# A change to a kernel

A Trainium2 kernel in raw Bass. Each change is traced through the code before it is run; then its result is given, and at the end why.

## The inputs

From the reference program:

~~~python
D_MODEL = 2048
BATCH = 1
SEQ = 256
DEPTH = 1
N_META = 16
BLOCK_Q = 128
ROPE_THETA = 500000.0
EPS = 1e-6
N_DIFF_HEADS = 8
DIFF_HEAD_DIM = 64
DIFF_V_DIM = 2 * DIFF_HEAD_DIM
DIFF_ROT_DIM = DIFF_HEAD_DIM // 4
N_FOX_HEADS = 8
FOX_HEAD_DIM = 128
N_BRANCH = 2
DIFF_QK_W = N_DIFF_HEADS * 2 * DIFF_HEAD_DIM
DIFF_V_W = N_DIFF_HEADS * DIFF_V_DIM
FOX_W = N_FOX_HEADS * FOX_HEAD_DIM
W_IN_SPLITS = (DIFF_QK_W, DIFF_QK_W, DIFF_V_W, FOX_W, FOX_W, FOX_W, N_FOX_HEADS, D_MODEL, D_MODEL)
W_IN_COLS = sum(W_IN_SPLITS)
PEER_HEADS = 8
PEER_N_KEYS = 128
PEER_N_EXPERTS = PEER_N_KEYS * PEER_N_KEYS
PEER_KEY_DIM = 128
PEER_HALF = PEER_KEY_DIM // 2
PEER_TOPK = 16
PEER_CHUNK = 128
kernel_name = 'hybrid_diff_fox_peer_meta'
_drawn_inputs = setup_inputs
def setup_inputs(seed: int = 0) -> dict:
    key = jax.random.key(seed)
    ks = jax.random.split(key, 24)
    f32 = jnp.float32
    nrm = lambda k, shape, sc: jax.random.normal(k, shape, f32) * sc
    L_ = DEPTH
    return {
        'x': nrm(ks[0], (BATCH, SEQ, D_MODEL), 1.0),
        'meta_tokens': nrm(ks[1], (N_META, D_MODEL), 1.0),
        'norm_mix_g': 1.0 + nrm(ks[2], (L_, D_MODEL), 0.02),
        'w_in': nrm(ks[3], (L_, D_MODEL, W_IN_COLS), D_MODEL ** -0.5),
        'b_forget': 2.0 + nrm(ks[4], (L_, N_FOX_HEADS), 0.5),
        'b_gate': nrm(ks[5], (L_, N_BRANCH, D_MODEL), 0.02),
        'diff_q_norm_g': 1.0 + nrm(ks[6], (L_, DIFF_HEAD_DIM), 0.02),
        'diff_k_norm_g': 1.0 + nrm(ks[7], (L_, DIFF_HEAD_DIM), 0.02),
        'fox_q_norm_g': 1.0 + nrm(ks[8], (L_, FOX_HEAD_DIM), 0.02),
        'fox_k_norm_g': 1.0 + nrm(ks[9], (L_, FOX_HEAD_DIM), 0.02),
        'lambda_q1': nrm(ks[10], (L_, DIFF_HEAD_DIM), 0.1),
        'lambda_k1': nrm(ks[11], (L_, DIFF_HEAD_DIM), 0.1),
        'lambda_q2': nrm(ks[12], (L_, DIFF_HEAD_DIM), 0.1),
        'lambda_k2': nrm(ks[13], (L_, DIFF_HEAD_DIM), 0.1),
        'diff_subln_g': 1.0 + nrm(ks[14], (L_, DIFF_V_DIM), 0.02),
        'w_branch_diff': nrm(ks[15], (L_, DIFF_V_W, D_MODEL), DIFF_V_W ** -0.5),
        'w_branch_fox': nrm(ks[16], (L_, FOX_W, D_MODEL), FOX_W ** -0.5),
        'w_out': nrm(ks[17], (L_, D_MODEL, D_MODEL), D_MODEL ** -0.5),
        'norm_peer_g': 1.0 + nrm(ks[18], (L_, D_MODEL), 0.02),
        'peer_w_query': nrm(ks[19], (L_, D_MODEL, PEER_HEADS * PEER_KEY_DIM), D_MODEL ** -0.5),
        'peer_sub_keys': nrm(ks[20], (L_, PEER_HEADS, 2, PEER_N_KEYS, PEER_HALF), PEER_HALF ** -0.5),
        'peer_expert_u': nrm(ks[21], (L_, PEER_N_EXPERTS, D_MODEL), D_MODEL ** -0.5),
        'peer_expert_v': nrm(ks[22], (L_, PEER_N_EXPERTS, D_MODEL), PEER_HEADS ** -0.5),
    }
def setup_inputs(seed=0):
    import zlib
    import numpy as np
    out = dict(_drawn_inputs(seed))
    spreads = {}
    factors = {'b_gate': 5.61,
     'diff_q_norm_g': 3.004,
     'diff_k_norm_g': 3.153,
     'fox_q_norm_g': 17.527,
     'fox_k_norm_g': 18.597,
     'lambda_q1': 6.328,
     'diff_subln_g': 9.302,
     'norm_peer_g': 11.389}
    for name, (base, spread) in spreads.items():
        noise = np.random.default_rng([zlib.crc32(name.encode()), seed]).standard_normal(out[name].shape)
        drawn = base * np.exp(spread * noise) if base else spread * noise
        out[name] = __import__('jax').numpy.asarray(drawn.astype(out[name].dtype))
    for name, factor in factors.items():
        out[name] = (out[name] * factor).astype(out[name].dtype)
    return out
~~~

## The kernel

This version passes the check below. Parts that the changes do not touch are left out, as marked.

~~~python
import numpy as np
from contextlib import ExitStack
import concourse.bass as bass
from concourse import mybir
F32 = mybir.dt.float32
F32R = mybir.dt.float32r
U32 = mybir.dt.uint32
BF16 = mybir.dt.bfloat16
ACT = mybir.ActivationFunctionType
ALU = mybir.AluOpType
AX = mybir.AxisListType
ds = bass.ds
P = 128
D = 2048
KC = D // P
META = 16
T = 256
L = META + T
HEADS = 8
PER_HEAD = 10
NK = 128
# ... lines 22 to 30 left out
HALF = 1024
# ... lines 32 to 38 left out
F_U = F_QUERY + B_QUERY
F_V = F_U + B_U
BLOCKS = F_V + B_V
PIECES = [(0, 2), (2, 4), (4, 8), (8, 12), (12, 16)]
STARTS = {a: n for n, (a, b) in enumerate(PIECES)}
QK_AT = {"dq": (0, T), "dk": (T, L), "fq": (T + L, T), "fk": (2 * T + L, L)}
QK_W = 2 * (T + L)
# ... lines 46 to 53 stand in the diff
          ("g_sub", 1), ("b_forget", 1), ("lambdas", 256), ("w_forget", KC * HEADS), ("sub_keys", HEADS * NK)]
def columns(table):
    at, out = 0, {}
# ... lines 57 to 60 left out
def shape_constants():
    at, width = columns(CONSTS)
    c = np.zeros((P, width), np.float32)
    def put(name, v):
        a, w = at[name]
        c[:, a:a + w] = v
# ... lines 67 to 80 left out
    put("mean64", bd)
    put("mean128", 1.0 / 128)
    put("mean2048", 1.0 / 2048)
    put("ident", np.eye(P))
    dense = (np.arange(T) < TD).reshape(2, P).T
    put("token", np.where(dense, np.arange(T).reshape(2, P).T, 0))
    put("coef", np.stack([np.where(dense, NK * TD, 1), np.where(dense, TD, NK)], 2).reshape(P, 4))
# ... lines 88 to 94 stand in the diff
    shape[dim] = n
    return ap.broadcast_to(shape)
class Chain:
    def __init__(self, eng, sem):
        self.eng, self.sem, self.base, self.n = eng, sem, 0, 0
    def link(self, ins, before_max=False):
        self.n += 1
        ins.then_inc(self.sem, 1)
        self.eng.wait_ge(self.sem, self.base + self.n)
        if before_max:
            self.stand(self.n)
# ... lines 106 to 108 left out
    def enter(self, i, per_turn):
        self.start = self.base + self.n
        self.base, self.n, self.per_turn = self.start + i * per_turn, 0, per_turn
# ... lines 112 to 118 stand in the diff
        def sem(name):
            return ctx.enter_context(nc.semaphore(name))
        arena = sb("arena", NK * T)
# ... lines 122 to 126 left out
        psum = ctx.enter_context(nc.psum_tensor("psum", [P, 8 * 512], F32))
        def bank(b, a=0, w=512):
            return psum[:, b * 512 + a:b * 512 + a + w]
        class Region:
            def __init__(self, a, b):
                self.a, self.b, self.first = a, b, a
            def take(self, w):
                a = self.a
                self.a += w
                assert self.a <= self.b, (self.a, self.b)
                return arena[:, a:a + w]
            def again(self):
                return Region(self.first, self.b)
            def sub(self, w):
                a = self.a
                self.take(w)
                return Region(a, a + w)
        MID = NK * T // 2
# ... lines 145 to 151 left out
        r_low = low.sub(MID - low.a)
# ... lines 153 to 156 left out
        C = {n: c_sb[:, a:a + w] for n, (a, w) in c_at.items()}
# ... lines 158 to 165 left out
        fg = [w0.take(L) for _ in range(4)]
# ... lines 167 to 169 left out
        w1 = r_work.again()
        qk_raw = w1.take(QK_W)
        qk_sq = w1.take(QK_W)
        qk_std = w1.take(QK_W)
        qk = w1.take(QK_W)
# ... lines 175 to 189 stand in the diff
        merged = w2.take(KC * T).rearrange("p (k t) -> p k t", k=KC)
        h1T = w2.take(KC * T).rearrange("p (k t) -> p k t", k=KC)
        br = [w2.take(T) for _ in range(2)]
        h2 = merged
        rows = r_o.again().take(2 * D)
        w3 = r_gates.again()
# ... lines 196 to 229 left out
        acc = got[2]
# ... lines 231 to 290 left out
        loaded, x_loaded = sem("constants_loaded"), [sem(f"x_loaded{n}") for n in range(4)]
        first_loaded, params_loaded, sums_done = sem("first_constants_loaded"), sem("params_loaded"), sem("sums_done")
        wf_split, wf_rest = sem("forget_weights_hi"), sem("forget_weights_lo")
        sq_done, ms_done, std_done = sem("squares_done"), sem("mean_square_done"), sem("std_done")
# ... lines 295 to 306 stand in the diff
        rows_ps, rows_act, rows_out = sem("h1_rows_psum"), sem("h1_rows_in_sbuf"), sem("h1_rows_stored")
        sc_ready, sc_taken, best_ready, best_exp = (
# ... lines 309 to 328 left out
        def hi_half(act, base, k):
            s = k % 4
            act.wait_ge(landed[s], base * 4 + 16 * (k // 4 + 1))
            nc.scalar.activation(whi[:, s * HALF:(s + 1) * HALF], raw[:, s * HALF:(s + 1) * HALF],
                                 ACT.Copy).then_inc(hi_done, 1)
        def lo_half(dve, base, k):
            s = k % 4
            dve.wait_ge(hi_done, base + k + 1)
            nc.vector.tensor_tensor(wlo[:, k % 2 * HALF:(k % 2 + 1) * HALF], raw[:, s * HALF:(s + 1) * HALF],
                                    f(whi[:, s * HALF:(s + 1) * HALF]), ALU.subtract).then_inc(lo_done, 1)
        def hi_block(act, b):
            act.wait_ge(block_landed[b % 3], 16 * (b // 3 + (b % 3 == 2)))
            nc.scalar.activation(whi[:, b % 2 * D:(b % 2 + 1) * D], slots[b % 3], ACT.Copy).then_inc(hi_done, 2)
        def lo_block(dve, b):
# ... lines 343 to 345 left out
            if LO_SPLIT <= b < B_U:
                for z in range(2):
                    nc.vector.tensor_tensor(lows[b % 2][:, z], *(t[:, z] for t in halves), ALU.subtract).then_inc(lo_done, 1)
            else:
                nc.vector.tensor_tensor(lows[b % 2], *halves, ALU.subtract).then_inc(lo_done, 2)
        @block.sync
        def _(sp):
            for k in range(0, KC, 4):
                sp.dma_start(xT[:, k:k + 4, :].rearrange("p k t -> p (k t)"),
                             x_t[:, k * L:(k + 4) * L]).then_inc(x_loaded[k // 4], 16)
                if k == 0:
                    sp.dma_start(c_sb[:, 0:FIRST_CONSTS], consts[:, 0:FIRST_CONSTS]).then_inc(first_loaded, 16)
# ... lines 358 to 362 left out
            sp.dma_start(p_sb, params).then_inc(params_loaded, 16)
            for s in range(2, 4):
                load(s, s)
            sp.dma_start(c_sb[:, FIRST_CONSTS:], consts[:, FIRST_CONSTS:]).then_inc(loaded, 16)
# ... lines 367 to 392 left out
            for n in range(B_U + B_V - 3):
# ... lines 394 to 399 left out
                if c == 1:
                    sp.wait_ge(row_used, ROWS)
                    sp.dma_start(acc[TS:P, :], h1_rows[TS:P, D:2 * D]).then_inc(acc_in, 16)
# ... lines 403 to 409 left out
            sp.dma_start(h1_low, h1_rows[:, 0:D]).then_inc(rows_back[0], 16)
# ... lines 411 to 422 left out
        def _(pe):
            mm = nc.tensor.matmul
# ... lines 425 to 452 left out
            def pair_block(base, k, b_free, b, both, hi, split=None):
                pe.wait_ge(bank_free, b_free)
                first, second = {}, {}
                if split is not None:
                    first, second = ({a - c: split + n + 1 for n, (a, _) in enumerate(PIECES) if c <= a < c + 8}
# ... lines 458 to 460 left out
            def mul_block(base, k, b_free, acc, hi, lo, split=None):
                pe.wait_ge(bank_free, b_free)
                first, second = {}, {}
                if split is not None:
                    first, second = ({a - c: split + n + 1 for n, (a, b) in enumerate(PIECES) if c <= a < c + 8}
# ... lines 466 to 481 left out
            pe.wait_ge(loaded, 16)
            kv = ([xhi[:, k, :] for k in range(KC)], [xlo[:, k, :] for k in range(KC)])
            qg = ([x_both[:, k, :, META:L] for k in range(KC)], [xhi[:, k, META:L] for k in range(KC)])
            with pe.Fori(0, HEADS) as i:
                def piece(name, a=0, w=None):
                    at, n = QK_AT[name]
                    return qk[:, at + a:at + (n if w is None else a + w)]
# ... lines 489 to 491 left out
                for p in range(PER_HEAD):
# ... lines 493 to 497 left out
                    if p == 2:
                        pe.wait_ge(bank_free, i * PER_HEAD + 4)
                        pe.wait_ge(o_ready, i * 2 + 1)
                        mm(bank(2, 0, T), C["mean64"], sq("dq"), start=True, stop=True)
                        mm(bank(3, 0, L), C["mean64"], sq("dk"), start=True, stop=True).then_inc(head_ms, 1)
                    if p == 4:
                        pe.wait_ge(bank_free, i * PER_HEAD + 6)
                        mm(bank(2, T, T), C["mean128"], sq("fq"), start=True, stop=True)
# ... lines 506 to 546 stand in the diff
                        pe.wait_ge(pt_ready, i * 2 + j + 1)
                        pe.wait_ge(o_ready, i * 2 + j + 1)
                        pe.wait_ge(v_ready, i * 2 + j + 1)
# ... lines 550 to 557 stand in the diff
                pe.wait_ge(bank_free, i * 2 + (F_BRANCH + q + 1))
                base = i * 4 + 2 * F_BRANCH
                pair_half(base, 2 * q, 2 + q % 2, both[0:8], hi[0:8], True, True, split[0])
# ... lines 561 to 580 left out
                    last = nc.tensor.transpose(bank(at, (k - first) * P, P), h1T[:, k, b * P:(b + 1) * P], C["ident"])
# ... lines 582 to 608 left out
                        last = nc.tensor.transpose(bank(4, k * P, P), x_twice[:, k].rearrange("p r t -> p (r t)"), C["ident"])
# ... lines 610 to 634 left out
            def value_block(base, c, first, last_one=False):
                q = c % 2
                hi_w = whi[:, q * D:(q + 1) * D]
                def part(b, j, at, weights, low_part, begin, end):
                    for n in range(2):
                        src = lows[q][:, j, n * 512:(n + 1) * 512] if low_part else hi_w[:, (2 * j + n) * 512:(2 * j + n + 1) * 512]
# ... lines 641 to 662 left out
                for j in range(2):
                    part(0, j, psum, Whi[q][:, 0:P], True, False, True).then_inc(half_done, 1)
# ... lines 665 to 672 left out
        def _(act):
# ... lines 674 to 683 left out
            A(rstd0, bank(7, 0, L), ACT.Sqrt, bias=eps).then_inc(std_done, 1)
            act.wait_ge(params_loaded, 16)
            A(wf_hi, C["w_forget"], ACT.Copy).then_inc(wf_split, 1)
# ... lines 687 to 689 left out
            for a, b in PIECES:
                act.wait_ge(normed, b)
                A(xhi[:, a:b, :], hn[:, a:b, :], ACT.Copy).then_inc(split_hi, 1)
# ... lines 693 to 696 left out
            A(z8, psum[0:HEADS, 6 * 512:6 * 512 + L], ACT.Identity, bias=C["b_forget"][0:HEADS, :]).then_inc(forget_z, 1)
            act.wait_ge(lam_dots, 1)
            A(scal[:, 4:6], scal[:, 2:4], ACT.Exp).then_inc(lam_exp, 1)
            act.wait_ge(forget_abs, 1)
            ch.link(A(fg[2][0:HEADS, :], fg[1][0:HEADS, :], ACT.Exp))
            A(fg[3][0:HEADS, :], fg[2][0:HEADS, :], ACT.Ln, bias=C["one"][0:HEADS, 0:1]).then_inc(forget_e, 1)
            act.wait_ge(padding_set, 1)
            with act.Fori(0, HEADS) as i:
                names = ["dq", "dk", "fq", "fk"]
                for p in range(PER_HEAD):
# ... lines 707 to 711 left out
                    if p in (0, 2):
                        at, n = QK_AT[names[p]]
                        A(qk_raw[:, at:at + n], bank(p % 2, T, T), ACT.Copy).then_inc(low_copied, 1)
# ... lines 715 to 718 left out
                    elif p < 6:
                        A(vT[p - 4], bank(p % 2, 0, L), ACT.Copy).then_inc(bank_free, 1)
                    else:
                        g = i * 4 + (p - 6)
                        A(gates[:, ds(g, 1), :].rearrange("p a t -> p (a t)"), bank(p % 2, T, T), ACT.Identity,
                          bias=C["b_gate"][:, ds(g, 1)]).then_inc(low_copied, 1)
                    if p == 9:
                        act.wait_ge(o_ms, i + 1)
                        A(o_std, bank(7, 0, T), ACT.Sqrt, bias=eps).then_inc(o_std_done, 1)
# ... lines 728 to 730 left out
                    if p in PAIRS:
                        act.wait_ge(low_added, i * len(PAIRS) + (PAIRS.index(p) + 1))
                        if p < 4:
                            at, n = QK_AT[names[p]]
# ... lines 735 to 746 stand in the diff
                            last = A(rope_a[a:a + 32, :], qk[b:b + 32, 0:T + L], ACT.Copy)
                        last.then_inc(rot_done, 1)
                    if p in (2, 4):
                        q, k = (("dq", "dk"), ("fq", "fk"))[p // 2 - 1]
                        act.wait_ge(head_ms, i * 2 + p // 2)
                        at, n = QK_AT[q]
                        A(qk_std[:, at:at + n], bank(2, 0 if p == 2 else T, T), ACT.Sqrt, bias=eps)
                        at, n = QK_AT[k]
                        A(qk_std[:, at:at + n], bank(3 if p == 2 else 4, 0, L), ACT.Sqrt,
                          bias=eps).then_inc(head_std, 1)
# ... lines 757 to 764 stand in the diff
                                s = prob[c][:, n * KEYS[0]:n * KEYS[0] + keys]
                                last = A(s, s, ACT.Exp, scale=-1.0, bias=neg_max[:, 2 * c + n:2 * c + n + 1],
                                         accum_out=zsum[:, 2 * c + n:2 * c + n + 1])
                            last.then_inc(exped, 1)
                    if p in (8, 9):
# ... lines 770 to 773 left out
                        A(oT[:, ds(i, 1), j, :].rearrange("p a t -> p (a t)"), bank(2, j * T, T),
                          ACT.Copy).then_inc(o_ready, 1)
            act.wait_ge(o_ready, 2 * HEADS + 1)
            for a, b in PIECES:
                if a == HEADS:
                    act.wait_ge(heads_normed, HEADS)
                A(yhi[:, a:b, :], oT[:, a % HEADS:a % HEADS + b - a, 0 if a >= HEADS else 1, :],
                  ACT.Copy).then_inc(split_hi, 1)
# ... lines 782 to 785 left out
            def branch_low(i, m):
                q, j = m // 2, m % 2
                act.wait_ge(bank_free, i * 2 + (F_BRANCH + q + 2))
                A(br[j], bank(2 * (1 - j) + q, T, T), ACT.Copy).then_inc(low_copied, 1)
# ... lines 790 to 803 left out
            for a, b in PIECES:
# ... lines 805 to 808 left out
                A(yhi[:, a:b, :], merged[:, a:b, :], ACT.Copy).then_inc(split_hi, 1)
# ... lines 810 to 821 left out
            A(rstd2, bank(7, 0, T), ACT.Sqrt, bias=eps).then_inc(std_done, 1)
            act.wait_ge(rows_ps, 1)
            A(rows[:, D + HALF:2 * D], bank(0, 0, HALF), ACT.Copy).then_inc(rows_act, 1)
            for a, b in PIECES:
                act.wait_ge(normed, KC + b)
                A(zhi[:, a:b], h2[:, a:b, :].rearrange("p k (g t) -> p k g t", t=TS), ACT.Copy).then_inc(split_hi, 1)
            act.wait_ge(rows_ps, 3)
            A(rows[:, 0:D], bank(2, 0, D), ACT.Copy)
            A(rows[:, D:D + HALF], bank(6, 0, HALF), ACT.Copy).then_inc(rows_act, 1)
            act.wait_ge(rows_act, 2)
            act.dma_start(h1_rows, rows).then_inc(rows_out, 16)
            act.wait_ge(normed, 2 * KC)
            A(x_twice, spread(h2[:, :, TD:T].unsqueeze(2), 2, 2), ACT.Copy).then_inc(x_doubled, 1)
# ... lines 835 to 843 left out
            def route_scores(t):
                act.wait_ge(scores_sb, t // 2 + 1)
                act.wait_ge(sc_taken, t + 1)
                A(sc, st[:, t // 2, 1 - t % 2, :, :], ACT.Copy).then_inc(sc_ready, 1)
            def route_gates(t):
                act.wait_ge(best_ready, t + 1)
                A(gate_exp, best, ACT.Exp, bias=neg_best, accum_out=gate_sum[:, 0:1]).then_inc(best_exp, 1)
            for q in range(B_QUERY):
                act.wait_ge(half_done, 2 * F_QUERY + 2 * q + 2)
                A(qT[:, q, :], bank(q % 2, T, T), ACT.Copy).then_inc(low_copied, 1)
# ... lines 854 to 877 left out
            def weight_hi(chunk, q):
                act.wait_ge(scaled, chunk + 1)
                A(Whi[q], one_weight(chunk), ACT.Copy)
                A(Wagain[q], one_weight(chunk)[:, P:TD], ACT.Copy).then_inc(w_hi, 1)
            for n in range(B_U):
# ... lines 883 to 889 left out
                A(one_weight(n), bank(U_BANKS[n % 4], TD, TD), ACT.Copy).then_inc(low_part, 1)
# ... lines 891 to 905 left out
            for j in range(2):
                act.wait_ge(low_products, j + 1)
                A(low_rows[0:TS, j * HALF:(j + 1) * HALF], psum[TS:P, 2048 + j * HALF:2048 + (j + 1) * HALF],
                  ACT.Copy).then_inc(low_sb, 1)
        @block.gpsimd
        def _(pool):
# ... lines 912 to 920 stand in the diff
            for h in range(HEADS):
# ... lines 922 to 927 stand in the diff
                s = row_buffer(n)
                if n >= RING:
                    pool.wait_ge(row_used, n - (RING if n <= ROWS else 2) + 1)
                h, table = n % ROWS, (u_rows, v_rows)[n // ROWS]
# ... lines 932 to 934 left out
            def scatter(b, at, gate):
                pool.indirect_dma_start(every, bass.IndirectOffsetOnAxis(at.bitcast(U32), 0), gate, None,
                                        compute_op=ALU.add).then_inc(scattered[b], 16)
# ... lines 938 to 972 left out
        def _(dve):
            V = nc.vector
            ch = Chain(dve, dve_s)
            for n in range(4):
                dve.wait_ge(sq_done, n + 1)
                V.tensor_reduce(sums[n], hn[:, 4 * n:4 * n + 4, :].rearrange("p k t -> p t k"), AX.X,
                                ALU.add).then_inc(sums_done, 1)
# ... lines 980 to 982 left out
            def x_lo(n):
                a, b = PIECES[n]
                dve.wait_ge(split_hi, n + 1)
                V.tensor_tensor(xlo[:, a:b, :], hn[:, a:b, :], f(xhi[:, a:b, :]), ALU.subtract).then_inc(split_lo, 1)
            dve.wait_ge(params_loaded, 16)
            for n, (a, b) in enumerate(PIECES):
                for k in range(a, b):
                    V.scalar_tensor_tensor(hn[:, k, :], xT[:, k, :], C["g_mix"][:, k:k + 1], rstd0, ALU.mult,
                                           ALU.mult).then_inc(normed, 1)
                if n:
                    x_lo(n - 1)
                else:
                    dve.wait_ge(wf_split, 1)
                    V.tensor_tensor(wf_lo, C["w_forget"], f(wf_hi), ALU.subtract).then_inc(wf_rest, 1)
# ... lines 997 to 1005 left out
            last.then_inc(lam_dots, 1)
# ... lines 1007 to 1009 left out
            dve.wait_ge(loaded, 16)
            dve.wait_ge(lam_exp, 1)
# ... lines 1012 to 1016 left out
            V.tensor_tensor(a_, a_, z, ALU.min).then_inc(forget_abs, 1)
            dve.wait_ge(forget_e, 1)
            ch.link(V.tensor_scalar(z, z, 0.0, None, ALU.min))
            ch.link(V.tensor_tensor(z, z, l_, ALU.subtract))
            V.tensor_tensor_scan(e_, C["one"][0:HEADS, :].broadcast_to([HEADS, L]), z, 0.0, ALU.mult, ALU.add).then_inc(cum_done, 1)
            dve.wait_ge(padding_set, 1)
            with dve.Fori(0, HEADS) as i:
                ch.enter(i, 10)
                def normed_piece(name):
# ... lines 1026 to 1036 stand in the diff
                for p in range(PER_HEAD):
                    for j in range(2):
                        dve.wait_ge(half_done, i * 20 + 2 * p + j + 1)
                        if (p, j) != (7, 0):
                            lo_half(dve, i * 20, 2 * p + j + 2)
                        if j and p in PAIRS:
                            dve.wait_ge(low_copied, i * len(PAIRS) + (PAIRS.index(p) + 1))
                            if p < 4:
                                at = QK_AT["dq" if p == 0 else "fq"][0]
                                into = qk_raw[:, at:at + T]
                            else:
                                into = gates[:, ds(i * 4 + (p - 6), 1), :].rearrange("p a t -> p (a t)")
                            V.tensor_tensor(into, bank(p % 2, 0, T), into, ALU.add).then_inc(low_added, 1)
                        if (p, j) == (3, 0):
                            dve.wait_ge(head_std, i * 2 + 1)
                            ch.link(V.reciprocal(qk_std[:, 0:T + L], qk_std[:, 0:T + L]))
                        if (p, j) == (3, 1):
                            normed_piece("dq")
# ... lines 1055 to 1063 stand in the diff
                            ch.link(V.reciprocal(qk_std[:, T + L:QK_W], qk_std[:, T + L:QK_W]))
                        if (p, j) == (5, 1):
                            normed_piece("fq")
# ... lines 1067 to 1079 stand in the diff
                            ch.link(V.tensor_scalar(zinv[:, 2:4], zinv[:, 2:4], neg_lam, None, ALU.mult))
                            for n, keys in enumerate(KEYS):
                                s = slice(n * KEYS[0], n * KEYS[0] + keys)
                                ch.link(V.tensor_scalar(prob[1][:, s], prob[1][:, s], zinv[:, 2 + n:3 + n], None,
                                                        ALU.mult))
                                last = V.scalar_tensor_tensor(prob[0][:, s], prob[0][:, s], zinv[:, n:n + 1],
                                                              prob[1][:, s], ALU.mult, ALU.add)
                            last.then_inc(prob_ready, 1)
                            lo_half(dve, i * 20, 2 * p + j + 2)
                        if (p, j) == (7, 1):
                            dve.wait_ge(exped, i * 3 + 3)
# ... lines 1091 to 1095 left out
                        if (p, j) == (9, 1):
                            dve.wait_ge(o_std_done, i + 1)
                            ch.link(V.reciprocal(o_std, o_std))
                            o = oT[:, ds(i, 1), 0, :].rearrange("p a t -> p (a t)")
                            V.scalar_tensor_tensor(o, o, C["g_sub"], o_std, ALU.mult, ALU.mult
                                                   ).then_inc(heads_normed, 1)
                        if (p, j) in ((7, 1), (8, 1)):
# ... lines 1103 to 1112 stand in the diff
                dve.wait_ge(split_hi, count + n + 1)
                V.tensor_tensor(ylo[:, a:b, :], src, f(yhi[:, a:b, :]), ALU.subtract).then_inc(split_lo, 1)
            dve.wait_ge(heads_normed, HEADS)
            for n, (a, b) in enumerate(PIECES):
# ... lines 1117 to 1127 left out
            def merge_sum(i, q):
                V.tensor_tensor(merged[:, ds(i * 2 + q, 1), :].rearrange("p a t -> p (a t)"), br[0], br[1],
                                ALU.add).then_inc(bank_free, 1)
# ... lines 1131 to 1151 left out
            with dve.Fori(0, B_OUT // 2) as i:
                ch.enter(i, 2)
                for q in range(2):
                    for j in range(2):
                        dve.wait_ge(half_done, i * 4 + (2 * F_OUT + 2 * q + j + 1))
                        if j:
# ... lines 1158 to 1160 left out
                            V.tensor_tensor(at, bank(q, 0, T), at, ALU.add).then_inc(bank_free, 1)
                        lo_half(dve, i * 4 + 2 * F_OUT, 2 * q + j + 2)
                        if j:
                            dve.wait_ge(bank_free, i * 2 + (F_OUT + q + 3))
                            V.tensor_scalar(h2[:, ds(i * 2 + q, 1), :].rearrange("p a t -> p (a t)"), at,
                                            C["g_peer"][:, ds(i * 2 + q, 1)], None, ALU.mult).then_inc(h2_weighted, 1)
                ch.leave(B_OUT // 2)
            def h2_lo(n):
                a, b = PIECES[n]
                dve.wait_ge(split_hi, 15 + n + 1)
                V.tensor_tensor(zlo[:, a:b], h2[:, a:b, :].rearrange("p k (g t) -> p k g t", t=TS), f(zhi[:, a:b]),
                                ALU.subtract).then_inc(split_lo, 1)
# ... lines 1173 to 1175 left out
            for n, (a, b) in enumerate(PIECES):
                dve.wait_ge(h2_weighted, b)
                V.tensor_tensor(h2[:, a:b, :], h2[:, a:b, :], spread(rstd2.unsqueeze(1), 1, b - a),
                                ALU.mult).then_inc(normed, b - a)
# ... lines 1180 to 1281 left out
            def expert_sum(n):
                dve.wait_ge(half_done, 2 * F_U + 2 * n + 2)
                dve.wait_ge(low_part, n + 1)
                V.tensor_tensor(W[:, n, :], bank(U_BANKS[n % 4], 0, TD), W[:, n, :], ALU.add).then_inc(bank_free, 1)
# ... lines 1286 to 1298 left out
            for c in range(B_V):
# ... lines 1300 to 1307 left out
                if c == B_V - 4:
                    dve.wait_ge(acc_moved, 16)
                    V.tensor_tensor(res[TS:P, :], res[TS:P, :], acc[TS:P, :], ALU.add).then_inc(sparse_out, 1)
            dve.wait_ge(rows_back[1], 16)
            for j in range(2):
                half = slice(j * HALF, (j + 1) * HALF)
                dve.wait_ge(low_products, j + 1)
                V.tensor_tensor(res[0:TS, half], psum[0:TS, 2048 + j * HALF:2048 + (j + 1) * HALF], h1_high[0:TS, half],
                                ALU.add).then_inc(res_sb, 1)
            for n in range(4):
                dve.wait_ge(rows_back[0], 16)
                dve.wait_ge(half_done, 2 * BLOCKS - 1 + n // 2)
                V.tensor_tensor(arena[:, n * 512:(n + 1) * 512], bank(n), h1_low[:, n * 512:(n + 1) * 512],
                                ALU.add).then_inc(out_sb, 1)
            for j in range(2):
# ... lines 1323 to 1325 left out
                V.tensor_tensor(res[0:TS, half], res[0:TS, half], low_rows[0:TS, half], ALU.add).then_inc(out_sb, 1)
def lay_out(inputs):
# ... lines 1328 to 1330 left out
    dq, dk, dv, fq, fk, fv, wf, ga, gb = (w_in[:, a:b] for a, b in zip(cuts[:-1], cuts[1:]))
# ... lines 1332 to 1341 left out
    first = cols.reshape(KC, P, F_U, P).transpose(2, 1, 0, 3).reshape(F_U, P, D)
    u = inputs["peer_expert_u"][0].reshape(P, NK, KC, P).transpose(1, 3, 2, 0).reshape(B_U, P, D)
    u_rows, v_rows = (np.ascontiguousarray(inputs[n][0].reshape(P, NK, D).transpose(1, 0, 2).reshape(NK * P, D))
                      for n in ("peer_expert_u", "peer_expert_v"))
    stream = np.empty((F_U + 2, 2, P, HALF), np.float32)
    for at, part in ((0, first), (F_U, u[0:2])):
        stream[at:at + len(part)] = part.reshape(len(part), P, 2, HALF).transpose(0, 2, 1, 3)
    stream = stream.reshape(2 * F_U + 4, P, HALF)
    tokens = np.concatenate([inputs["meta_tokens"], inputs["x"][0]], 0)
    x_t = np.ascontiguousarray(tokens.T.reshape(KC, P, L).transpose(1, 0, 2).reshape(P, KC * L))
    at, width = columns(PARAMS)
    params = np.zeros((P, width), np.float32)
    def put(name, v):
        a, w = at[name]
        params[0:v.shape[0], a:a + w] = v
# ... lines 1357 to 1359 left out
    put("g_dq", np.tile(inputs["diff_q_norm_g"][0][half], 2)[:, None])
    put("g_dk", np.tile(inputs["diff_k_norm_g"][0][half], 2)[:, None])
# ... lines 1362 to 1368 left out
    put("sub_keys", inputs["peer_sub_keys"][0].transpose(1, 3, 0, 2).reshape(P, HEADS * NK))
    return {"stream": stream, "u_cols": u.reshape(NK * P, D), "u_rows": u_rows, "v_rows": v_rows, "x_t": x_t, "params": params, "consts": shape_constants()}
def kernel(**inputs):
# ... lines 1372 to 1374 left out
    arrays = lay_out(inputs)
    nc = bacc.Bacc("TRN2", target_bir_lowering=False, num_devices=1)
# ... lines 1377 to 1383 stand in the diff
~~~

## The check

Each version is built for the chip and then run in the instruction-level simulator with its race detector on. The run must end, and the outputs must be finite and agree with the reference within bounds. A version can fail by a data race, a semaphore race, a deadlock, NaN or inf, wrong values, a read of memory that it has not written, or a refusal by the build. The simulator fills memory that was never written with NaN and refuses most reads of bytes that still belong to an earlier tile.

## Change 1, to the kernel above

~~~diff
--- before.py
+++ after.py
@@ -46,8 +46,9 @@
 PAIRS = (0, 2, 6, 7, 8, 9)
 KEYS = (META + P, META + 2 * P)
 SC_W = sum(KEYS)
+PT_W = 2 * P + META + P + META
 CONSTS = [("mean2048", P), ("eps", 1), ("rope_cos", T + L), ("rope_sin", T + L), ("mask", SC_W), ("mean64", P),
-          ("mean128", P), ("ident", P), ("one", 1), ("rows01", 3),
+          ("mean128", P), ("ident", P), ("one", 1),
           ("iota16", TOPK), ("token", 2), ("coef", 4)]
 FIRST_CONSTS = P + 1
 PARAMS = [("g_mix", KC), ("g_peer", KC), ("b_gate", 2 * KC), ("g_dq", 1), ("g_dk", 1), ("g_fq", 1), ("g_fk", 1),
@@ -88,7 +89,6 @@
     put("iota16", np.arange(TOPK)[None, :])
     put("eps", EPS)
     put("one", 1.0)
-    put("rows01", [[1, 0, 0], [0, 1, -1]] + [[0, 0, 0]] * (P - 2))
     return c
 def spread(ap, dim, n):
     shape = list(ap.shape)
@@ -112,7 +112,7 @@
     def leave(self, turns):
         assert self.n == self.per_turn, (self.n, self.per_turn)
         self.base, self.n = self.start + turns * self.per_turn, 0
-def hybrid_layer(nc, stream, u_cols, u_rows, v_rows, x_t, params, consts, h1_rows, gates_at, out):
+def hybrid_layer(nc, stream, u_cols, u_rows, v_rows, x_t, params, consts, h1_rows, gates_at, cum_at, out):
     with ExitStack() as ctx:
         def sb(name, cols, dt=F32):
             return ctx.enter_context(nc.sbuf_tensor(name, [P, cols], dt))
@@ -175,15 +175,15 @@
         assert w1.a <= r_work.a + KC * L
         w1.a = w0.a
         rope_a, rope_b = w1.take(T + L), qk_sq[:, 0:T + L]
-        cum_rows = r_low.again().take(HEADS * L)
+        cum_keys = r_low.again().take(HEADS * L)
         o_sq, o_std = small[:, T + L:2 * T + L], small[:, 2 * T + L + SC_W:3 * T + L + SC_W]
-        padded = w1.sub(768 + T + L + 2 * 640)
-        cum_q, cum_k = padded.take(T), padded.take(L)
+        padded = w1.sub(768 + 2 * PT_W)
         vT = [w1.take(L), small[:, T:T + L]]
         prob = [w1.take(SC_W) for _ in range(2)] + [small[:, 2 * T + L:2 * T + L + SC_W]]
         v = [padded.take(384) for _ in range(2)]
-        pT = [padded.take(640) for _ in range(2)]
-        padded = padded.again().take(768 + T + L + 2 * 640)
+        pT = [padded.take(PT_W) for _ in range(2)]
+        padded = padded.again().take(768 + 2 * PT_W)
+        fox_mask, cum_queries = w1.take(SC_W), w1.take(2 * HEADS)
         sm = w1.take(24)
         neg_max, zsum, zinv = sm[:, 0:6], sm[:, 6:12], sm[:, 12:18]
         w2 = r_work.again()
@@ -295,12 +295,13 @@
         h2_weighted = sem("h2_weighted")
         normed, split_hi, split_lo = sem("normed"), sem("x_hi_done"), sem("x_lo_done")
         forget_ps, forget_z, forget_e = sem("forget_logits"), sem("forget_z"), sem("forget_ln")
-        forget_abs, cum_done, cum_moved, lam_dots, lam_exp = (
-            sem("forget_abs"), sem("cum_done"), sem("cum_moved"), sem("lambda_dots"), sem("lambda_exp"))
+        forget_abs, cum_done, cum_stored, cum_moved, lam_dots, lam_exp = (
+            sem("forget_abs"), sem("cum_done"), sem("cum_stored"), sem("cum_moved"), sem("lambda_dots"),
+            sem("lambda_exp"))
         dve_s, act_s = sem("vector_chain"), sem("scalar_chain")
         head_ms, head_std, head_normed = sem("head_mean_square"), sem("head_std"), sem("head_normed")
         rot_done, roped = sem("rope_swapped"), sem("roped")
-        cum_fixed, scored, masked, exped = sem("cum_rows_fixed"), sem("scored"), sem("masked"), sem("exponentials")
+        mask_keys, mask_ready, scored, masked, exped = sem("fox_mask_keys"), sem("fox_mask_ready"), sem("scored"), sem("masked"), sem("exponentials")
         prob_ready, vt_done, v_ready = sem("probabilities"), sem("v_transposed"), sem("v_ready")
         pt_done, pt_ready, pv_done, o_ready = sem("p_transposed"), sem("p_ready"), sem("pv_done"), sem("heads_out")
         sig_done, key_scores, scores_sb = sem("sigmoids"), sem("head_key_scores"), sem("head_scores_in_sbuf")
@@ -506,41 +507,37 @@
                         mm(bank(4, 0, L), C["mean128"], sq("fk"), start=True, stop=True).then_inc(head_ms, 1)
                     if p == 5:
                         pe.wait_ge(roped, i + 1)
-                        for c, b in enumerate((3, 6)):
-                            r = slice(64 * c, 64 * c + 64)
-                            for n, keys in enumerate(KEYS):
+                        for n, keys in enumerate(KEYS):
+                            for c, b in enumerate((3, 6)):
+                                r = slice(64 * c, 64 * c + 64)
                                 last = mm(bank(b, n * KEYS[0], keys), piece("dq", n * P, P)[r], piece("dk", 0, keys)[r],
                                           start=True, stop=True)
                         last.then_inc(scored, 1)
                     if p == 6:
                         pe.wait_ge(head_normed, i * 2 + 2)
-                        pe.wait_ge(cum_fixed, i + 1)
                         for n, keys in enumerate(KEYS):
-                            acc = bank(4, n * KEYS[0], keys)
-                            mm(acc, piece("fq", n * P, P), piece("fk", 0, keys), start=True, stop=False)
-                            last = mm(acc, cum_q[:, n * P:(n + 1) * P], cum_k[:, 0:keys], start=False, stop=True)
+                            last = mm(bank(4, n * KEYS[0], keys), piece("fq", n * P, P), piece("fk", 0, keys),
+                                      start=True, stop=True)
                         last.then_inc(scored, 1)
                     if p in (5, 6):
                         j, b = p - 5, (7, 5)[p - 5]
                         pe.wait_ge(bank_free, i * PER_HEAD + p + 2)
-                        nc.tensor.transpose(psum[0:META, b * 512:b * 512 + P], vT[j][:, 0:META], C["ident"])
+                        nc.tensor.transpose(psum[0:META, b * 512 + 2 * P:b * 512 + 3 * P], vT[j][:, 2 * P:L], C["ident"])
                         for n in range(2):
-                            last = nc.tensor.transpose(bank(b, P + n * P, P), vT[j][:, META + n * P:META + (n + 1) * P],
-                                                       C["ident"])
+                            last = nc.tensor.transpose(bank(b, n * P, P), vT[j][:, n * P:(n + 1) * P], C["ident"])
                         last.then_inc(vt_done, 1)
                     if p in (7, 8):
                         j, b = p - 7, (3, 4)[p - 7]
                         pe.wait_ge(prob_ready, i * 2 + j + 1)
                         src = prob[0 if j == 0 else 2]
                         for n in range(2):
-                            a = n * KEYS[0]
-                            nc.tensor.transpose(psum[0:META, b * 512 + n * P:b * 512 + (n + 1) * P],
-                                                src[:, a:a + META], C["ident"])
-                            nc.tensor.transpose(bank(b, T + n * P, P), src[:, a + META:a + META + P], C["ident"])
+                            nc.tensor.transpose(bank(b, n * P, P), src[:, n * KEYS[0]:n * KEYS[0] + P], C["ident"])
+                        nc.tensor.transpose(bank(b, 2 * P, P), src[:, KEYS[0] + P:KEYS[0] + 2 * P], C["ident"])
+                        nc.tensor.transpose(psum[0:META, b * 512 + 3 * P:b * 512 + 4 * P], src[:, P:KEYS[0]], C["ident"])
                         if j == 0:
                             pe.wait_ge(v_ready, i * 2 + 1)
-                        last = nc.tensor.transpose(bank(7, 384, P) if j == 0 else bank(6, 0, P),
-                                                   src[:, KEYS[0] + META + P:SC_W], C["ident"])
+                        a = 7 * 512 + 3 * P if j == 0 else 6 * 512
+                        last = nc.tensor.transpose(psum[0:META, a:a + P], src[:, KEYS[0] + 2 * P:SC_W], C["ident"])
                         last.then_inc(pt_done, 1)
                     if p in (8, 9):
                         j = p - 8
@@ -550,8 +547,9 @@
                         if j:
                             mm(bank(7, 0, T), C["mean128"], o_sq, start=True, stop=True).then_inc(o_ms, 1)
                         mm(bank(2, j * T, T), v[j][:, 0:P], pT[j][:, 0:T], start=True, stop=False)
-                        mm(bank(2, j * T, T), v[j][:, P:2 * P], pT[j][:, T:2 * T], start=False, stop=False)
-                        mm(bank(2, j * T + P, P), v[j][:, 2 * P:3 * P], pT[j][:, 2 * T:2 * T + P],
+                        mm(bank(2, j * T + P - META, META + P), v[j][:, P:2 * P], pT[j][:, T:T + META + P],
+                           start=False, stop=False)
+                        mm(bank(2, j * T + T - META, META), v[j][:, 2 * P:3 * P], pT[j][:, T + META + P:PT_W],
                            start=False, stop=True).then_inc(pv_done, 1)
             hi, both = [yhi[:, k, :] for k in range(KC)], [y_both[:, k] for k in range(KC)]
             def branch_block(i, q, split):
@@ -735,12 +733,6 @@
                             A(qk_sq[:, at:at + n], qk_raw[:, at:at + n], ACT.Square).then_inc(bank_free, 1)
                         else:
                             act.nop().then_inc(bank_free, 1)
-                    if p == 3:
-                        act.wait_ge(cum_moved, 32 * HEADS)
-                        first, second, minus = (C["rows01"][0:2, n:n + 1] for n in range(3))
-                        A(cum_q[0:2, :], cum_rows[0:2, ds(i * L + META, T)], ACT.Identity, scale=first, bias=second)
-                        A(cum_k[0:2, :], cum_rows[0:2, ds(i * L, L)], ACT.Identity, scale=minus,
-                          bias=first).then_inc(cum_fixed, 1)
                     if p == 4:
                         act.wait_ge(head_normed, i * 2 + 1)
                         for a, b in ((0, 32), (32, 0), (64, 96), (96, 64)):
@@ -757,8 +749,8 @@
                     if p in (5, 6):
                         j, b = p - 5, (7, 5)[p - 5]
                         act.wait_ge(vt_done, i * 2 + j + 1)
-                        A(v[j][0:META, 0:P], psum[0:META, b * 512:b * 512 + P], ACT.Copy)
-                        A(v[j][:, P:3 * P], bank(b, P, 2 * P), ACT.Copy).then_inc(v_ready, 1)
+                        A(v[j][0:META, 2 * P:3 * P], psum[0:META, b * 512 + 2 * P:b * 512 + 3 * P], ACT.Copy)
+                        A(v[j][:, 0:2 * P], bank(b, 0, 2 * P), ACT.Copy).then_inc(v_ready, 1)
                         for c in ((0, 1), (2,))[j]:
                             act.wait_ge(masked, i * 3 + c + 1)
                             for n, keys in enumerate(KEYS):
@@ -912,9 +904,26 @@
             nc.gpsimd.memset(padded, 0.0).then_inc(padding_set, 1)
             nc.gpsimd.memset(zeros, 0.0).then_inc(zero_set, 1)
             pool.wait_ge(cum_done, 1)
-            for h in range(HEADS):
-                for r in range(2):
-                    pool.dma_start(cum_rows[r:r + 1, h * L:(h + 1) * L], fg[2][h:h + 1, :]).then_inc(cum_moved, 16)
+            pool.dma_start(cum_at, fg[2][0:HEADS, :]).then_inc(cum_stored, 16)
+            pool.wait_ge(cum_stored, 16)
+            pool.dma_start(cum_keys, cum_at.rearrange("h t -> (h t)").unsqueeze(0).broadcast_to([P, HEADS * L])
+                           ).then_inc(cum_moved, 16)
+            for n in range(2):
+                pool.dma_start(cum_queries[:, n * HEADS:(n + 1) * HEADS],
+                               cum_at[:, META + n * P:META + (n + 1) * P].rearrange("h q -> q h"),
+                               allow_slow_non_contiguous=True).then_inc(cum_moved, 16)
+            def mask_head(h):
+                pool.wait_ge(masked, 3 * h)
+                for n, keys in enumerate(KEYS):
+                    at = slice(n * KEYS[0], n * KEYS[0] + keys)
+                    nc.gpsimd.tensor_tensor(fox_mask[:, at], C["mask"][:, at], cum_keys[:, h * L:h * L + keys],
+                                            ALU.subtract).then_inc(mask_keys, 1)
+                for n, keys in enumerate(KEYS):
+                    at = slice(n * KEYS[0], n * KEYS[0] + keys)
+                    pool.wait_ge(mask_keys, 2 * h + n + 1)
+                    last = nc.gpsimd.tensor_scalar(fox_mask[:, at], fox_mask[:, at],
+                                                   cum_queries[:, n * HEADS + h:n * HEADS + h + 1], None, ALU.add)
+                last.then_inc(mask_ready, 1)
             pool.wait_ge(zero_set, 1)
             blank = gates_at.rearrange("p c t -> p (c t)")
             width = NK * TD // HEADS
@@ -922,6 +931,10 @@
                 pool.wait_ge(o_ready, 2 * h + 1)
                 pool.dma_start(blank[:, h * width:(h + 1) * width].rearrange("p (a n) -> p a n", n=P),
                                spread(zeros.unsqueeze(1), 1, width // P)).then_inc(zeroed, 16)
+                if h == 0:
+                    pool.wait_ge(loaded, 16)
+                    pool.wait_ge(cum_moved, 48)
+                mask_head(h)
             pool.wait_ge(zeroed, 16 * HEADS)
             every = gates_at.rearrange("p c t -> (p c t)").unsqueeze(1)
             def gather(n):
@@ -1026,11 +1039,11 @@
                     at, n = QK_AT[name]
                     return V.scalar_tensor_tensor(qk[:, at:at + n], qk_raw[:, at:at + n], C["g_" + name],
                                                   qk_std[:, at:at + n], ALU.mult, ALU.mult)
-                def mask_max(c, b):
+                def mask_max(c, b, mask):
                     for n, keys in enumerate(KEYS):
                         a = n * KEYS[0]
                         last = V.tensor_tensor_reduce(out=prob[c][:, a:a + keys], in0=bank(b, a, keys),
-                                                      in1=C["mask"][:, a:a + keys], scale=-1.0, scalar=3e38,
+                                                      in1=mask[:, a:a + keys], scale=-1.0, scalar=3e38,
                                                       op0=ALU.add, op1=ALU.min,
                                                       accum_out=neg_max[:, 2 * c + n:2 * c + n + 1])
                     last.then_inc(masked, 1)
@@ -1055,9 +1068,9 @@
                             normed_piece("dk").then_inc(head_normed, 1)
                         if (p, j) == (4, 1):
                             dve.wait_ge(head_normed, i * 2 + 1)
+                            ch.link(V.tensor_tensor(rope_b, qk[:, 0:T + L], C["rope_cos"], ALU.mult))
                             dve.wait_ge(rot_done, i + 1)
                             ch.link(V.tensor_tensor(rope_a, rope_a, C["rope_sin"], ALU.mult))
-                            ch.link(V.tensor_tensor(rope_b, qk[:, 0:T + L], C["rope_cos"], ALU.mult))
                             V.tensor_tensor(qk[:, 0:T + L], rope_b, rope_a, ALU.add).then_inc(roped, 1)
                         if (p, j) == (5, 0):
                             dve.wait_ge(head_std, i * 2 + 2)
@@ -1067,13 +1080,14 @@
                             normed_piece("fk").then_inc(head_normed, 1)
                             dve.wait_ge(scored, 1)
                             dve.wait_ge(scored, i * 2 + 1)
-                            mask_max(0, 3)
+                            mask_max(0, 3, C["mask"])
                         if (p, j) == (6, 0):
-                            mask_max(1, 6)
+                            mask_max(1, 6, C["mask"])
                         if (p, j) == (6, 1):
                             dve.wait_ge(scored, 2)
                             dve.wait_ge(scored, i * 2 + 2)
-                            mask_max(2, 4)
+                            dve.wait_ge(mask_ready, i + 1)
+                            mask_max(2, 4, fox_mask)
                         if (p, j) == (7, 0):
                             dve.wait_ge(exped, i * 3 + 2)
                             ch.link(V.reciprocal(zinv[:, 0:4], zsum[:, 0:4]))
@@ -1103,10 +1117,12 @@
                             c = p - 7
                             dve.wait_ge(pt_done, i * 2 + c + 1)
                             b = (3, 4)[c]
-                            V.tensor_copy(pT[c][0:META, 0:T], psum[0:META, b * 512:b * 512 + T])
-                            V.tensor_copy(pT[c][:, T:2 * T], bank(b, T, T))
-                            V.tensor_copy(pT[c][:, 2 * T:2 * T + P],
-                                          bank(7, 384, P) if c == 0 else bank(6, 0, P)).then_inc(pt_ready, 1)
+                            V.tensor_copy(pT[c][:, 0:T], bank(b, 0, T))
+                            V.tensor_copy(pT[c][:, T + META:T + META + P], bank(b, T, P))
+                            V.tensor_copy(pT[c][0:META, T:T + META], psum[0:META, b * 512 + 4 * P - META:b * 512 + 4 * P])
+                            a = (7 * 512 + 4 * P if c == 0 else 6 * 512 + P) - META
+                            V.tensor_copy(pT[c][0:META, T + META + P:PT_W], psum[0:META, a:a + META]
+                                          ).then_inc(pt_ready, 1)
                 ch.leave(HEADS)
             def piece_lo(src, n, count):
                 a, b = PIECES[n]
@@ -1377,7 +1393,8 @@
     aps = {n: nc.dram_tensor(n, a.shape, F32, kind="ExternalInput").ap() for n, a in arrays.items()}
     h1_rows = nc.dram_tensor("h1_rows", (P, 2 * D), F32, kind="Internal").ap()
     gates_at = nc.dram_tensor("gates", (P, NK, TD), F32, kind="Internal").ap()
+    cum_at = nc.dram_tensor("cum_logf", (HEADS, L), F32, kind="Internal").ap()
     out = nc.dram_tensor("out", (T, D), F32, kind="ExternalOutput").ap()
-    hybrid_layer(nc, aps["stream"], aps["u_cols"], aps["u_rows"], aps["v_rows"], aps["x_t"], aps["params"], aps["consts"], h1_rows, gates_at, out)
+    hybrid_layer(nc, aps["stream"], aps["u_cols"], aps["u_rows"], aps["v_rows"], aps["x_t"], aps["params"], aps["consts"], h1_rows, gates_at, cum_at, out)
     r = run_bass_kernel_spmd(nc, [arrays], core_ids=[0])
     return r.results[0]["out"].reshape(1, T, D)
~~~

### Trace

1. The diff, in order.
   - Constants: `PT_W = 2 * P + META + P + META` = 416, and `rows01` leaves `CONSTS` and `shape_constants`.
   - Signature and `kernel`: a new DRAM tensor `cum_at` (8, 272).
   - Layout: `cum_rows` becomes `cum_keys`, now used on 128 partitions. `padded` shrinks to 768 + 832. `fox_mask` (416) and `cum_queries` (16) are new.
   - Semaphores: `cum_stored`, `mask_keys` and `mask_ready` are added, `cum_fixed` is removed.
   - PE: the p=5 scores are reordered, the rank-2 matmul at p=6 goes, v and P are cut into 128+128+16 keys, and the PV matmuls change.
   - Act: the cum rows at p=3 go, and the v copies move.
   - Pool: DMAs through `cum_at`, and `mask_head`.
   - DVE: `mask_max` takes a mask, a rope multiply moves before `rot_done`, and the pT copies change.

2. Layout sums. With X the offset after `rope_a`, the old code took `padded` 2576, `vT` 272, `prob` 832 and `sm` 24, ending at X+3704. The new code has `padded` to X+1600, `vT[0]` to 1872, `prob` to 2704, `fox_mask` to 3120, `cum_queries` to 3136 and `sm` to 3160. It ends lower, so it fits. Inside `padded`, v takes 2·384 = 768 and pT takes 2·416 = 832, exactly the `sub` size. `w1.a = w0.a` puts this region above `fg`, so `cum_queries` cannot overlay the DMA source `fg[2]`.

3. Is `cum_keys` a new overlay hazard? Its columns equal those of `cum_rows`: 8·272 = 2176 from `r_low.again()`. The old DMAs wrote partitions 0 and 1 there after the same `cum_done`, and Act read them up to head 7. A full-height user of these columns would already have met that lifetime. Other users of `r_low` lie in lines left out. The lifetime now ends with Pool's read in head 7, before `mask_ready` = 8, which DVE waits for in (6,1). Act's `exped` and everything after the head loop follow from it.

4. The cum data path. `pool.wait_ge(cum_done, 1)` precedes the store of `fg[2]`, the same source as before. `cum_stored` ≥ 16 precedes both kinds of read of `cum_at`. The Trainium skill's DMA page says that only the full count of 16 per DMA means the data has landed, and that a dependent DMA needs this wait. Three DMAs raise `cum_moved` to 48, and the only wait is for 48, the full total, so no partial mix of increments can satisfy it. `pool.wait_ge(loaded, 16)` covers `C["mask"]`.

5. Shapes and legality. The broadcast source is [128, 2176] with step 0, a repeated source, which is permitted. `cum_queries[:, n*8:(n+1)*8]` receives `cum_at[:, 16+n*128:144+n*128]` as q by h, [128, 8], with the slow form declared. Both sides are F32, and no transpose mode is asked of the Pool queue. `mask_head` uses SBUF operands only, so the ban on Pool in PSUM is not touched. The scalar is an F32 [128, 1] column.

6. Does the Pool arithmetic match? Old: row 0 is cum_q times 1, row 1 is 1 times −cum_k, so cum_q − cum_k was added to the score. New: mask − cum_k, then + `cum_queries[:, n*8+h]`. For head h, block n, key k this reads `h*L + k` with k counted from 0, as `cum_k[:, 0:keys]` did. The query offset is META + n·128, also as before. The sign agrees.

7. Pool ordering. In head 0, `mask_keys` becomes 1 and 2, and the two `tensor_scalar` instructions wait for 1 and 2. In head 7 they wait for 15 and 16. Each core rereads its own partitions, and the wait is there besides. `last.then_inc(mask_ready, 1)` sits on the second; each Q7 core handles its share in order, so both are finished. Overwriting `fox_mask` in head h waits for `masked` ≥ 3h: three increments per head, the third from `mask_max(2, ...)`. At h=0 the wait is for 0, at h=4 for 12, at h=7 for 21. DVE reads after `mask_ready` ≥ i+1.

8. Can the new Pool to DVE edge close a cycle? Pool waits for `o_ready` ≥ 2h+1 before `mask_head(h)`. PE waits for the same `i * 2 + 1` at p=2, before the scores of head i. At i=0 the value 1 comes from a line left out, but PE needs it as well. For head h the value needs only heads before h, and `masked` 3h likewise. DVE asks for `mask_ready` only at (6,1). The zeroing DMA between them is not waited for inside the loop. No cycle.

9. v chunks. Transposes put keys 0:128 and 128:256 in columns 0:256 of bank 7 or 5, and keys 256:272 in rows 0:16 of columns 256:384. Act copies the first to `v[j][:, 0:2 * P]` and the second to `v[j][0:META, 2P:3P]`. Rows 16:128 of the third block stay zero from `memset(padded, 0.0)`, for which Act waits through `padding_set` before its loop.

10. P chunks. Bank b holds block 0 keys 0:128 at 0:128, block 1 keys 0:128 at 128:256, block 1 keys 128:256 at 256:384, and block 0 keys 128:144 in rows 0:16 at 384:512. The last chunk, block 1 keys 256:272, goes to bank 7 columns 384:512 or bank 6 columns 0:128. All fit. Bank 7 is guarded by the kept `v_ready` wait.

11. Are the copies of only 16 query columns a loss? Block 0 query q sits at position 16+q; under a causal mask, keys 128 to 143 need q ≥ 112. The copy takes columns 496:512 of bank b, which are q = 112 to 127. In block 1, keys 256 to 271 need q ≥ 240: the copy takes bank 7 columns 496:512, or bank 6 columns 112:128. The dropped entries are zero if the mask is causal; the lines filling `mask` are left out, but cumulative forget terms and `META + P` keys for block 0 agree with that.

12. PV. The first matmul covers all 256 queries with keys 0:128. The second writes columns j·256+112 to +256, 144 wide, with pT columns 256:400: 16 from block 0, then 128 from block 1. The third writes the last 16 columns with pT 400:416. `start=True` covers all T columns first, so the later ones add. pT rows 16:128 in the two narrow blocks are zero from the memset and no copy touches them. No operand is unwritten.

13. PSUM in the scores. At p=5 row groups 0 and 64 now alternate, but c=0 writes bank 3 and c=1 bank 6, so no two row tiles share a bank. The skill's TensorE page has matmuls complete in program order, so the increment on the last covers all four. At p=6 bank 4 gets columns 0:144 and 144:416, each a complete group. `head_normed` ≥ 2i+2 still puts Act's read of bank 4 first.

14. Rope. `rope_b` overlays `qk_sq`'s dq and dk part. Its PE reader finished before `head_ms`, then `head_std`, which DVE waited for at (3,0). Writing it before `rot_done` only reads `qk` beside Act's reads. `rope_a` is still touched after `rot_done`, and the final write of `qk` follows too. The link count per turn is unchanged, so `ch.enter(i, 10)` holds.

15. Removed pieces. Every printed use of `cum_fixed`, `cum_q`, `cum_k` and `rows01` goes together. Act's dropped `cum_moved` wait guarded the removed reads, and Pool now waits for the full count itself.

16. Weighing. No printed line gives a fault. The riskiest new access is DVE reading `fox_mask` while Pool refills it; `dve.wait_ge(mask_ready, i + 1)` and `pool.wait_ge(masked, 3 * h)` close both directions. What remains is the full-height use of `r_low` and the unseen mask lines. The forecast is a pass.

Verdict before the run: it passes the check (chance of passing: 82 in 100).

### Result

The version passed the check. It also gave the right result on a Trainium2 chip.

## Why change 1 passed

A near version was refused by the build:

~~~text
ValueError: Your last dimension for cum_logf ap.ap=[[1, 128], [272, 8]] isn't contiguous! This results in O(n) DMAs for 1 element each. Fix or silence with `dma_start(..., allow_slow_non_contiguous=True)` or `with nc.allow_non_contiguous_dma(reason=...)`, which add [1, 1] padding
  line 1393, in kernel: hybrid_layer(nc, aps["stream"], aps["u_cols"], aps["u_rows"], aps["v_rows"], aps["x_t"], aps["params"], aps["consts"], h1_rows, gates_at, cum_at, out)
  line 902, in hybrid_layer: @block.gpsimd
  line 912, in _: pool.dma_start(cum_queries[:, n * HEADS:(n + 1) * HEADS],
~~~

From that version to this one:

~~~diff
--- before.py
+++ after.py
@@ -302,5 +302,5 @@
         head_ms, head_std, head_normed = sem("head_mean_square"), sem("head_std"), sem("head_normed")
         rot_done, roped = sem("rope_swapped"), sem("roped")
-        mask_ready, scored, masked, exped = sem("fox_mask_ready"), sem("scored"), sem("masked"), sem("exponentials")
+        mask_keys, mask_ready, scored, masked, exped = sem("fox_mask_keys"), sem("fox_mask_ready"), sem("scored"), sem("masked"), sem("exponentials")
         prob_ready, vt_done, v_ready = sem("probabilities"), sem("v_transposed"), sem("v_ready")
         pt_done, pt_ready, pv_done, o_ready = sem("p_transposed"), sem("p_ready"), sem("pv_done"), sem("heads_out")
@@ -911,12 +911,17 @@
             for n in range(2):
                 pool.dma_start(cum_queries[:, n * HEADS:(n + 1) * HEADS],
-                               cum_at[:, META + n * P:META + (n + 1) * P].rearrange("h q -> q h")).then_inc(cum_moved, 16)
+                               cum_at[:, META + n * P:META + (n + 1) * P].rearrange("h q -> q h"),
+                               allow_slow_non_contiguous=True).then_inc(cum_moved, 16)
             def mask_head(h):
                 pool.wait_ge(masked, 3 * h)
                 for n, keys in enumerate(KEYS):
                     at = slice(n * KEYS[0], n * KEYS[0] + keys)
-                    last = nc.gpsimd.scalar_tensor_tensor(fox_mask[:, at], C["mask"][:, at],
-                                                          cum_queries[:, n * HEADS + h:n * HEADS + h + 1],
-                                                          cum_keys[:, h * L:h * L + keys], ALU.add, ALU.subtract)
+                    nc.gpsimd.tensor_tensor(fox_mask[:, at], C["mask"][:, at], cum_keys[:, h * L:h * L + keys],
+                                            ALU.subtract).then_inc(mask_keys, 1)
+                for n, keys in enumerate(KEYS):
+                    at = slice(n * KEYS[0], n * KEYS[0] + keys)
+                    pool.wait_ge(mask_keys, 2 * h + n + 1)
+                    last = nc.gpsimd.tensor_scalar(fox_mask[:, at], fox_mask[:, at],
+                                                   cum_queries[:, n * HEADS + h:n * HEADS + h + 1], None, ALU.add)
                 last.then_inc(mask_ready, 1)
             pool.wait_ge(zero_set, 1)
~~~

The place closest to breaking is how the forget terms now reach the fox scores. The removed rank-2 matmul added cum_q − cum_k in PSUM; now Pool builds `fox_mask` from `cum_keys` and `cum_queries`, both read back from `cum_at`.

The near version's message names the load of `cum_queries`: its source has `ap=[[1, 128], [272, 8]]`, a last step of 272 elements, so one descriptor per element. The builder's rule, stated in the message, refuses such an access unless it is declared. The passing version adds `allow_slow_non_contiguous=True`; the transfer stays slow but is accepted.

The same step replaced Pool's `scalar_tensor_tensor` by `tensor_tensor`, a wait on `mask_keys`, and `tensor_scalar`. The build stopped at the DMA, so whether the single instruction would have been refused or wrong is not run.

Ordering holds through `pool.wait_ge(cum_stored, 16)` before the reads of `cum_at`, `pool.wait_ge(cum_moved, 48)` for all three loads, `dve.wait_ge(mask_ready, i + 1)` before DVE reads, and `pool.wait_ge(masked, 3 * h)` before Pool overwrites. The DMA page of the Trainium skill supports the first two: only the full count means the data landed.

The trace in hindsight. The forecast was right. Step 5 decided the build question ("the slow form declared"), and steps 4 and 7 the ordering.

Recounted: `padded` 768 + 832 = 1600, end X+3160 against X+3704; `cum_keys` 8·272 = 2176; `mask_keys` 15 and 16 in head 7; `masked` 21.

Step 11 rested on the left-out lines that fill `mask` for causality, step 3 on the left-out users of `r_low`, and step 8 on the left-out line that first raises `o_ready`. The pass in the simulator settles these for this check, and the correct chip result agrees for that run.

To carry over. When a rank-2 bias matmul is replaced by a mask built from a DRAM round trip, check that a transposed load with a strided last dimension is declared to the builder, that each dependent DMA waits for the full count, and that the reused mask buffer is guarded in both directions.
